# A change to a kernel

A Trainium2 kernel in Tile. Each change is traced through the code before it is run; then its result is given, and at the end why.

## The inputs

From the reference program:

~~~python
D_MODEL = 1024
BATCH = 1
SEQ = 512
DEPTH = 2
D_PLE = 256
HEAD_DIM = 64
N_HEADS_SGU = 4
N_HEADS_RET = 6
N_HEADS_FOX = 6
W_SGU = N_HEADS_SGU * HEAD_DIM
W_RET = N_HEADS_RET * HEAD_DIM
W_FOX = N_HEADS_FOX * HEAD_DIM
D_MIX = W_SGU + W_RET + W_FOX
CHUNK = 128
D_FF = 4 * D_MODEL
CONV_WIDTH = 3
ROPE_BASE = 10000.0
RMS_EPS = 1e-6
IN_SPLIT_SIZES = (W_SGU, W_SGU, W_RET, W_RET, W_RET, W_RET, W_FOX, W_FOX, W_FOX, N_HEADS_FOX)
N_IN = sum(IN_SPLIT_SIZES)
IN_SPLIT_POINTS = tuple(int(v) for v in np.cumsum(IN_SPLIT_SIZES)[:-1])
kernel_name = "hymba_style_sgu_retention_fox_block"
_drawn_inputs = setup_inputs
def setup_inputs(seed: int = 0) -> dict:
    key = jax.random.key(seed)
    ks = jax.random.split(key, 24)
    f32 = jnp.float32
    def nrm(k, shape, scale):
        return jax.random.normal(k, shape, f32) * scale
    def gain(k, shape):
        return 1.0 + 0.05 * jax.random.normal(k, shape, f32)
    return {
        "x": nrm(ks[0], (BATCH, SEQ, D_MODEL), 1.0),
        "p": nrm(ks[1], (DEPTH, BATCH, SEQ, D_PLE), 1.0),
        "positions": jnp.broadcast_to(jnp.arange(SEQ, dtype=jnp.int32)[None, :], (BATCH, SEQ)),
        "mix_pre_g": gain(ks[2], (DEPTH, D_MODEL)),
        "w_in": nrm(ks[3], (DEPTH, D_MODEL, N_IN), D_MODEL ** -0.5),
        "sgu_v_g": gain(ks[4], (DEPTH, N_HEADS_SGU, HEAD_DIM)),
        "sgu_w": nrm(ks[5], (DEPTH, N_HEADS_SGU, CHUNK, CHUNK), CHUNK ** -0.5),
        "sgu_b": 1.0 + 0.01 * jax.random.normal(ks[6], (DEPTH, N_HEADS_SGU, CHUNK), f32),
        "fox_b_f": 3.0 + 0.5 * jax.random.normal(ks[7], (DEPTH, N_HEADS_FOX), f32),
        "w_o": nrm(ks[8], (DEPTH, D_MIX, D_MODEL), D_MIX ** -0.5),
        "mix_post_g": gain(ks[9], (DEPTH, D_MODEL)),
        "ffn_pre_g": gain(ks[10], (DEPTH, D_MODEL)),
        "w_gate": nrm(ks[11], (DEPTH, D_MODEL, D_FF), D_MODEL ** -0.5),
        "w_up": nrm(ks[12], (DEPTH, D_MODEL, D_FF), D_MODEL ** -0.5),
        "conv_w": nrm(ks[13], (DEPTH, CONV_WIDTH, D_FF), CONV_WIDTH ** -0.5),
        "conv_b": nrm(ks[14], (DEPTH, D_FF), 0.01),
        "w_down": nrm(ks[15], (DEPTH, D_FF, D_MODEL), D_FF ** -0.5),
        "ffn_post_g": gain(ks[16], (DEPTH, D_MODEL)),
        "ple_pre_g": gain(ks[17], (DEPTH, D_MODEL)),
        "w_ple_gate": nrm(ks[18], (DEPTH, D_MODEL, D_MODEL), D_MODEL ** -0.5),
        "w_ple_proj": nrm(ks[19], (DEPTH, D_PLE, D_MODEL), D_PLE ** -0.5),
        "ple_post_g": gain(ks[20], (DEPTH, D_MODEL)),
    }
def setup_inputs(seed=0):
    import zlib
    import numpy as np
    out = dict(_drawn_inputs(seed))
    spreads = {}
    factors = {'sgu_v_g': 94.059, 'sgu_b': 200.0, 'conv_b': 8.0, 'ple_pre_g': 4.199, 'fox_b_f': 26.28}
    for name, (base, spread) in spreads.items():
        noise = np.random.default_rng([zlib.crc32(name.encode()), seed]).standard_normal(out[name].shape)
        drawn = base * np.exp(spread * noise) if base else spread * noise
        out[name] = __import__('jax').numpy.asarray(drawn.astype(out[name].dtype))
    for name, factor in factors.items():
        out[name] = (out[name] * factor).astype(out[name].dtype)
    return out
~~~

## The kernel

This version passes the check below. Lines that stand in the diff are not repeated here, as marked.

~~~python
# ... lines 1 to 5 stand in the diff
F32 = mybir.dt.float32
F32R = mybir.dt.float32r
BF16 = mybir.dt.bfloat16
I32 = mybir.dt.int32
AF = mybir.ActivationFunctionType
ALU = mybir.AluOpType
AX = mybir.AxisListType
P = 128
D = 1024
S = 512
NCH = 4
DEPTH = 2
KB = 8
DFF = 4096
NIN = 3206
EPS = 1e-6
# ... lines 22 to 27 stand in the diff
    left = Decimal("6.28318530717958647692528676655900576839433879875021")
    parts = []
    for k in range(4):
        m, e = math.frexp(float(left))
        q = math.floor(m * 64) / 64 if k < 3 else m
        c = float(np.float32(math.ldexp(q, e)))
        parts.append(c)
        left -= Decimal(c)
    parts.append(float(np.float32(float(left))))
    return parts
def constants():
    idx = np.arange(P, dtype=np.float64)
    lg = np.log(1.0 - 2.0 ** (-5.0 - np.arange(6, dtype=np.float64)))
    diff = idx[None, :] - idx[:, None]
    decay = np.where(diff >= 0, np.exp(lg[:, None, None] * np.maximum(diff, 0.0)), 0.0) / 8.0
    qdec = np.exp(lg[:, None] * (idx + 1.0))
    kdec = np.exp(lg[:, None] * (P - 1.0 - idx)) / 8.0
    cd = np.exp(lg * P)
    hf = np.repeat(np.arange(2), 64)
    c = {}
    c["ident"] = np.eye(P)
    c["decay"] = decay.transpose(1, 0, 2).reshape(P, 6 * P)
    c["qdec"] = np.stack([qdec[2 * p + hf] for p in range(3)], 1).reshape(P, 3 * P)
    c["kdec"] = kdec.T
    c["cd"] = np.stack([cd[2 * p + hf] for p in range(3)], 1)
    c["invf"] = (10000.0 ** (-np.arange(32, dtype=np.float64) / 32))[np.arange(P) % 32][:, None]
    c["cum"] = np.concatenate([(idx[:, None] <= idx[None, :]).astype(np.float64), np.ones((P, 384))], 1)
    c["mask"] = np.where(idx[None, :] <= idx[:, None], 0.0, -1e30)
# ... lines 56 to 82 stand in the diff
    ident = const("ident")
    invf = const("invf")
    posi = wk("posi", dt=I32)
    G.dma_start(out=posi, in_=a["positions"][0:1, :].to_broadcast([P, S]))
    mask = wk("mask", (P, P))
    G.dma_start(out=mask, in_=a["c_mask"])
    decay = const("decay")
    qdec = const("qdec")
# ... lines 91 to 102 stand in the diff
        V.tensor_copy(ang, posi)
        V.tensor_scalar(out=ang, in0=ang, scalar1=invf[:, 0:1], scalar2=None, op0=ALU.mult)
        V.tensor_scalar(out=n, in0=ang, scalar1=float(1.0 / (2.0 * np.pi)), scalar2=ROUND, op0=ALU.mult, op1=ALU.add)
        V.tensor_scalar(out=n, in0=n, scalar1=-ROUND, scalar2=None, op0=ALU.add)
        for part in two_pi_parts():
            V.scalar_tensor_tensor(out=ang, in0=n, scalar=-part, in1=ang, op0=ALU.mult, op1=ALU.add)
        V.tensor_scalar(out=ang, in0=ang, scalar1=3.1415925, scalar2=-3.1415925, op0=ALU.min, op1=ALU.max)
        A.activation(sinT, ang, AF.Sin)
        V.scalar_tensor_tensor(out=n, in0=ang, scalar=-1.0, in1=ang, op0=ALU.mult, op1=ALU.max)
        V.tensor_scalar(out=n, in0=n, scalar1=-1.0, scalar2=float(np.pi / 2), op0=ALU.mult, op1=ALU.add)
        A.activation(cosT, n, AF.Sin)
    def rstd(parts, n, width=1, eng=None):
        e = eng or V
        vh = small("vh", width)
        if len(parts) == 2:
            e.tensor_tensor(out=vh, in0=parts[0], in1=parts[1], op=ALU.add)
            src = vh
        else:
            src = parts[0]
        e.tensor_scalar(out=vh, in0=src, scalar1=0.5 / n, scalar2=0.5 * EPS, op0=ALU.mult, op1=ALU.add)
        y = small("y", width)
        yi = y.bitcast(I32)
        e.tensor_scalar(out=yi, in0=vh.bitcast(I32), scalar1=1, scalar2=None, op0=ALU.logical_shift_right)
        e.tensor_scalar(out=yi, in0=yi, scalar1=-1, scalar2=MAGIC, op0=ALU.mult, op1=ALU.add)
        t = small("t", width)
        for _ in range(3):
            if width == 1:
                e.tensor_scalar(out=t, in0=y, scalar1=y[:, 0:1], scalar2=vh[:, 0:1], op0=ALU.mult, op1=ALU.mult)
                e.tensor_scalar(out=y, in0=t, scalar1=1.5, scalar2=y[:, 0:1], op0=ALU.subtract, op1=ALU.mult)
            else:
                e.tensor_tensor(out=t, in0=y, in1=y, op=ALU.mult)
                e.tensor_tensor(out=t, in0=t, in1=vh, op=ALU.mult)
# ... lines 135 to 146 stand in the diff
        r = rstd([ss], D)
        for hf in range(2):
            cs = slice(hf * 512, hf * 512 + 512)
            h = wk("h")
            V.scalar_tensor_tensor(out=h, in0=x[:, c, cs], scalar=r[:, 0:1], in1=g[:, cs], op0=ALU.mult, op1=ALU.mult)
            ps = bank("hps")
            for k in range(4):
                T.transpose(ps[:, k * P:(k + 1) * P], h[:, k * P:(k + 1) * P], ident)
            pv = ps.rearrange("p (k t) -> p k t", k=4)
            ks, ts = slice(hf * 4, hf * 4 + 4), slice(c * P, c * P + P)
            split(hT[:, 0, ks, ts], hT[:, 1, ks, ts], pv)
    def post_chunk(c, halves, g):
        ss, fg = [], []
        for hf, src in enumerate(halves):
            s1 = small("s1", 1)
            A.activation(junk()[:, 0:512], src, AF.Square, accum_out=s1)
            f = wk("fg")
            V.tensor_tensor(out=f, in0=src, in1=g[:, hf * 512:hf * 512 + 512], op=ALU.mult)
            ss.append(s1)
            fg.append(f)
        r = rstd(ss, D)
        for hf in range(2):
# ... lines 169 to 180 stand in the diff
            split(t[:, 0, :], t[:, 1, :], raw[:, hf * 512:hf * 512 + 512])
            ts.append(t)
        return lambda k, i: ts[k // 4][:, i, (k % 4) * P:(k % 4) * P + P]
    def tm_units(w, row, col, n, nk):
        units = []
        for k in range(0, nk, 2):
# ... lines 187 to 193 stand in the diff
                units.append(t)
        return units
    def mm3(ps, l_hi, l_lo, r_hi, r_lo, first, last):
        T.matmul(ps, lhsT=l_hi, rhs=r_hi, start=first, stop=False)
        T.matmul(ps, lhsT=l_hi, rhs=r_lo, start=False, stop=False)
        T.matmul(ps, lhsT=l_lo, rhs=r_hi, start=False, stop=last)
    def tm_mm(ps, act, k, c, u, n, first, last):
        ts = slice(c * P, c * P + P)
        mm3(ps[:, 0:n], act[:, 0, k, ts], act[:, 1, k, ts], u[:, 0, 0:n], u[:, 1, 0:n], first, last)
    def fm_mm(ps, act, w, t0, t1):
        for k in range(KB):
            mm3(ps[:, t0:t1], w(k, 0), w(k, 1), act[:, 0, k, t0:t1], act[:, 1, k, t0:t1], k == 0, k == KB - 1)
    def tm_chunk_major(act, units, n, done):
        nk = len(units)
        for c in range(NCH):
            ps = bank()
            for k in range(nk):
                tm_mm(ps, act, k, c, units[k], n, k == 0, k == nk - 1)
            done(c, ps)
    def to_concat(cc, blk, o):
        ps = bank("cps")
        for c in range(NCH):
            T.transpose(ps[:, c * P:(c + 1) * P], o[:, c * P:(c + 1) * P], ident)
# ... lines 217 to 238 stand in the diff
        ps = bank("sbps")
# ... lines 240 to 246 stand in the diff
        def uv_done(c, ps):
            A.activation(au[:, c, :], ps[:, 0:256], AF.Gelu_apprx_tanh)
            A.activation(av[:, c, :], ps[:, 256:512], AF.Gelu_apprx_tanh)
        tm_chunk_major(hT, tm_units(w_in, 0, C_U, 512, KB), 512, uv_done)
        tm_chunk_major(hT, tm_units(w_in, 0, C_RV, 384, KB), 384, lambda c, ps: V.tensor_copy(rv[:, c, :], ps[:, 0:384]))
        ss = small("ss16", 16, bufs=2)
        for hf in range(2):
            sq = wk("sq")
            src = a16[:, 1536 + hf * 512:1536 + hf * 512 + 512]
            A.activation(sq, src, AF.Square)
            V.tensor_reduce(out=ss[:, hf * 8:hf * 8 + 8], in_=sq.rearrange("p (g d) -> p g d", d=64), axis=AX.X, op=ALU.add)
        r16 = rstd([ss], 64, 16)
        for c in range(NCH):
            v3 = av[:, c, :].rearrange("p (h d) -> p h d", h=4)
            V.tensor_tensor(out=v3, in0=v3, in1=r16[:, c * 4:c * 4 + 4].unsqueeze(2).to_broadcast([P, 4, 64]), op=ALU.mult)
            V.tensor_tensor(out=av[:, c, :], in0=av[:, c, :], in1=gv, op=ALU.mult)
        oa = [wk("oa") for _ in range(2)]
        for c2 in range(2):
            ps = bank("sps")
            pv = ps.rearrange("p (c h d) -> p c h d", c=2, h=4)
            for c in range(2):
                for h in range(4):
                    T.matmul(pv[:, c, h, :], lhsT=wT[:, h * P:(h + 1) * P], rhs=av[:, c2 * 2 + c, h * 64:h * 64 + 64], start=True, stop=True)
            for h in range(4):
                ov = oa[h // 2].rearrange("p (c s d) -> p c s d", c=NCH, s=2)
                V.scalar_tensor_tensor(
                    out=ov[:, c2 * 2:c2 * 2 + 2, h % 2, :], in0=pv[:, :, h, :], scalar=bT[:, h:h + 1],
                    in1=au[:, c2 * 2:c2 * 2 + 2, h * 64:h * 64 + 64], op0=ALU.add, op1=ALU.mult)
        for b in range(2):
            to_concat(cc, b, oa[b])
        tm_chunk_major(hT, tm_units(w_in, 0, C_RG, 384, KB), 384, lambda c, ps: A.activation(sg[:, c, :], ps[:, 0:384], AF.Silu))
        lf = small("lf", 24)
        lfv = lf.rearrange("p (c h) -> p c h", c=NCH)
        def fv_done(c, ps):
            A.copy(fv[:, c, :], ps[:, 0:384])
            V.tensor_tensor(out=lfv[:, c, :], in0=ps[:, 384:390], in1=fb, op=ALU.add)
        tm_chunk_major(hT, tm_units(w_in, 0, C_FV, 390, KB), 390, fv_done)
        e, z, z2, q = (small(n, 24) for n in ("e", "z", "z2", "q"))
        V.scalar_tensor_tensor(out=e, in0=lf, scalar=-1.0, in1=lf, op0=ALU.mult, op1=ALU.max)
        A.activation(e, e, AF.Exp, scale=-1.0)
        V.tensor_scalar(out=z, in0=e, scalar1=2.0, scalar2=None, op0=ALU.add)
        V.reciprocal(z, z)
        V.tensor_tensor(out=z, in0=z, in1=e, op=ALU.mult)
        V.tensor_tensor(out=z2, in0=z, in1=z, op=ALU.mult)
        V.tensor_scalar(out=q, in0=z2, scalar1=1.0 / 17, scalar2=None, op0=ALU.mult)
        for d in (15, 13, 11, 9, 7, 5, 3):
            V.scalar_tensor_tensor(out=q, in0=q, scalar=1.0 / d, in1=z2, op0=ALU.add, op1=ALU.mult)
        V.scalar_tensor_tensor(out=q, in0=q, scalar=1.0, in1=z, op0=ALU.add, op1=ALU.mult)
        V.tensor_scalar(out=lf, in0=lf, scalar1=0.0, scalar2=None, op0=ALU.min)
        V.scalar_tensor_tensor(out=lf, in0=q, scalar=-2.0, in1=lf, op0=ALU.mult, op1=ALU.add)
        if dbg:
            dbg(f"lf{l}", lf)
        ps = bank("cumps")
        for c in range(NCH):
            T.matmul(ps[0:6, c * P:512], lhsT=lfv[:, c, :], rhs=cum[:, 0:512 - c * P], start=c == 0, stop=c == NCH - 1)
        A.copy(cst[:, 0, :], ps[0:6, :])
        V.memset(cst[:, 1, :], 1.0)
        A.mul(cst[:, 2, :], ps[0:6, :], -1.0)
        def fox_proj(p):
            tiles = []
            for i, c0 in enumerate((C_FQ, C_FK)):
                w = fm_unit(w_in, c0 + p * P)
                ps = bank("fps")
                fm_mm(ps, hT, w, 0, S)
                for s in range(2):
                    t = wk("fq" if i == 0 else "fk")
                    if i == 0:
                        A.mul(t[0:64, :], ps[s * 64:s * 64 + 64, :], 0.125)
                    else:
                        A.copy(t[0:64, :], ps[s * 64:s * 64 + 64, :])
                    h = 2 * p + s
                    G.dma_start(out=t[64:66, :], in_=cst[h:h + 1, i:i + 2, :])
                    tiles.append(t)
            return tiles
        def fox_attend(p, tiles):
            o = wk("fo")
            ov = o.rearrange("p (c s d) -> p c s d", c=NCH, s=2)
            for s in range(2):
                h = 2 * p + s
                q, k = tiles[s], tiles[2 + s]
                nm, den = small("nm", 4), small("den", 4)
                ops = bank("ops")
                for c in range(NCH):
                    n = (c + 1) * P
                    ps = bank("sps")
                    T.matmul(ps[:, 0:n], lhsT=q[0:66, c * P:n], rhs=k[0:66, 0:n], start=True, stop=False)
                    T.matmul(ps[:, c * P:n], lhsT=ident_b, rhs=mask_b, start=False, stop=True)
                    V.tensor_reduce(out=nm[:, c:c + 1], in_=ps[:, 0:n], axis=AX.X, op=ALU.max, negate=True)
                    e = wk("pe")
                    A.activation(e[:, 0:n], ps[:, 0:n], AF.Exp, bias=nm[:, c:c + 1], accum_out=den[:, c:c + 1])
                    tp = bank("tps")
                    for j in range(c + 1):
                        T.transpose(tp[:, j * P:(j + 1) * P], e[:, j * P:(j + 1) * P], ident)
                    et = wk("pt")
                    (A.copy if c % 2 else V.tensor_copy)(et[:, 0:n], tp[:, 0:n])
                    for j in range(c + 1):
                        T.matmul(ops[:, c * 64:c * 64 + 64], lhsT=et[:, j * P:(j + 1) * P], rhs=fv[:, j, h * 64:h * 64 + 64], start=j == 0, stop=j == c)
                V.reciprocal(den, den)
                V.tensor_tensor(out=ov[:, :, s, :], in0=ops[:, 0:256].rearrange("p (c d) -> p c d", c=NCH), in1=den.unsqueeze(2).to_broadcast([P, NCH, 64]), op=ALU.mult)
            to_concat(cc, 5 + p, o)
        def ret_proj(p):
            res = []
            for c0 in (C_RQ, C_RK):
                w = fm_unit(w_in, c0 + p * P)
                ps = bank("rps")
                fm_mm(ps, hT, w, 0, S)
                r, m = wk("rr"), wk("rm")
                for s in (0, 64):
                    A.mul(r[s:s + 32, :], ps[s + 32:s + 64, :], -1.0)
                    A.copy(r[s + 32:s + 64, :], ps[s:s + 32, :])
                V.tensor_tensor(out=m, in0=ps, in1=cosT, op=ALU.mult)
                V.tensor_tensor(out=r, in0=r, in1=sinT, op=ALU.mult)
                V.tensor_tensor(out=m, in0=m, in1=r, op=ALU.add)
                res.append(m)
            return res
        def ret_core(p, q, k):
            inn = []
            for s in range(2):
                fs = slice(s * 64, s * 64 + 64)
                ps = bank("ips")
                for c in range(NCH):
                    T.matmul(ps[:, c * P:(c + 1) * P], lhsT=k[fs, c * P:(c + 1) * P], rhs=q[fs, c * P:(c + 1) * P], start=True, stop=True)
                t = wk("inn")
                h = 2 * p + s
                V.tensor_tensor(out=t.rearrange("p (c t) -> p c t", c=NCH), in0=ps.rearrange("p (c t) -> p c t", c=NCH),
                                in1=decay[:, h * P:(h + 1) * P].unsqueeze(1).to_broadcast([P, NCH, P]), op=ALU.mult)
                inn.append(t)
            ps = bank("kps")
            for c in range(NCH - 1):
                T.transpose(ps[:, c * P:(c + 1) * P], k[:, c * P:(c + 1) * P], ident)
            kt = wk("kt")
            for s in range(2):
                h = 2 * p + s
                kv = kt[:, 0:384].rearrange("p (c s d) -> p c s d", c=3, s=2)[:, :, s, :]
                V.tensor_scalar(out=kv, in0=ps[:, 0:384].rearrange("p (c s d) -> p c s d", c=3, s=2)[:, :, s, :], scalar1=kdec[:, h:h + 1], scalar2=None, op0=ALU.mult)
            qd = wk("qd")
            V.tensor_tensor(out=qd.rearrange("p (c t) -> p c t", c=NCH), in0=q.rearrange("p (c t) -> p c t", c=NCH),
                            in1=qdec[:, p * P:(p + 1) * P].unsqueeze(1).to_broadcast([P, NCH, P]), op=ALU.mult)
            kvp = bank("kvps")
            for c in range(NCH - 1):
                for s in range(2):
                    h = 2 * p + s
                    T.matmul(kvp[s * 64:s * 64 + 64, c * 64:c * 64 + 64], lhsT=kt[:, c * P + s * 64:c * P + s * 64 + 64], rhs=rv[:, c, h * 64:h * 64 + 64], start=True, stop=True)
            R = wk("R")
            V.tensor_copy(R[:, 0:64], kvp[:, 0:64])
            for c in (1, 2):
                V.scalar_tensor_tensor(out=R[:, c * 64:c * 64 + 64], in0=R[:, c * 64 - 64:c * 64], scalar=cd[:, p:p + 1], in1=kvp[:, c * 64:c * 64 + 64], op0=ALU.mult, op1=ALU.add)
            ops = [bank("rops") for _ in range(2)]
            for c in range(NCH):
                for s in range(2):
                    h = 2 * p + s
                    fs = slice(s * 64, s * 64 + 64)
                    dst = ops[s][:, c * 64:c * 64 + 64]
                    T.matmul(dst, lhsT=inn[s][:, c * P:(c + 1) * P], rhs=rv[:, c, h * 64:h * 64 + 64], start=True, stop=c == 0)
                    if c:
                        T.matmul(dst, lhsT=qd[fs, c * P:(c + 1) * P], rhs=R[fs, c * 64 - 64:c * 64], start=False, stop=True)
            sq = wk("rsq")
            for s in range(2):
                A.activation(sq[:, s * 256:s * 256 + 256], ops[s][:, 0:256], AF.Square)
            ss = small("ss8", 8, bufs=2)
            V.tensor_reduce(out=ss, in_=sq.rearrange("p (g d) -> p g d", d=64), axis=AX.X, op=ALU.add)
            r8 = rstd([ss], 64, 8)
            o = wk("ro")
            ov = o.rearrange("p (c s d) -> p c s d", c=NCH, s=2)
            sv = sg[:, :, p * P:(p + 1) * P].rearrange("p c (s d) -> p c s d", s=2)
            for s in range(2):
                V.tensor_tensor(out=ov[:, :, s, :], in0=ops[s][:, 0:256].rearrange("p (c d) -> p c d", c=NCH), in1=r8[:, s * 4:s * 4 + 4].unsqueeze(2).to_broadcast([P, NCH, 64]), op=ALU.mult)
            V.tensor_tensor(out=ov, in0=ov, in1=sv, op=ALU.mult)
            to_concat(cc, 2 + p, o)
        f0 = fox_proj(0)
        r0 = ret_proj(0)
        fox_attend(0, f0)
        f1 = fox_proj(1)
        ret_core(0, *r0)
        fox_attend(1, f1)
        r1 = ret_proj(1)
        f2 = fox_proj(2)
        ret_core(1, *r1)
        fox_attend(2, f2)
        r2 = ret_proj(2)
        ret_core(2, *r2)
        if dbg:
            dbg(f"cc{l}", cc.bitcast(F32))
        return cc
    def out_proj(l, cc, g, nxt):
        w = a["w_o"][l]
        order = (0, 1, 5, 6, 7, 2, 3, 4)
# ... lines 434 to 440 stand in the diff
                tm_mm(first[c], cc, k, c, u, 512, i == 0, i == KB - 1)
        def done(c, ps):
            post_chunk(c, (first[c], ps), g)
            nxt(c)
        tm_chunk_major(cc, tm_units(w, 0, 512, 512, KB), 512, done)
    def ffn(l, hT, g, nxt):
        cpar = wk("cpar")
        G.dma_start(out=cpar[0:96, 0:P], in_=a["conv_w"][l].rearrange("j (b f) -> (j b) f", f=P))
# ... lines 449 to 459 stand in the diff
                A.activation(cv, gps, AF.Identity, bias=cw[:, 3, B:B + 1], scale=cw[:, 2, B:B + 1])
                V.scalar_tensor_tensor(out=cv[:, 1:S], in0=gps[:, 0:S - 1], scalar=cw[:, 1, B:B + 1], in1=cv[:, 1:S], op0=ALU.mult, op1=ALU.add)
                V.scalar_tensor_tensor(out=cv[:, 2:S], in0=gps[:, 0:S - 2], scalar=cw[:, 0, B:B + 1], in1=cv[:, 2:S], op0=ALU.mult, op1=ALU.add)
                A.activation(cv, cv, AF.Gelu_apprx_tanh)
                V.tensor_tensor(out=cv, in0=cv, in1=ups, op=ALU.mult)
                split(act[:, 0, b, :], act[:, 1, b, :], cv)
            b = 0
            if q == 0:
                ws = []
                for b in range(2):
                    ws.append(fm_unit(a["w_gate"][l], b * P))
                    ws.append(fm_unit(a["w_up"][l], b * P))
                pss = [bank("gu") for _ in range(4)]
                for t0 in (0, 256):
                    for w, ps in zip(ws, pss):
                        fm_mm(ps, hT, w, t0, t0 + 256)
                finish(0, pss[0], pss[1])
                finish(1, pss[2], pss[3])
                b = 2
            while b < KB:
                col = (q * KB + b) * P
                w = fm_unit(a["w_gate"][l], col)
                gps = bank("gps")
                fm_mm(gps, hT, w, 0, S)
                w = fm_unit(a["w_up"][l], col)
                ups = bank("ups")
                fm_mm(ups, hT, w, 0, S)
                finish(b, gps, ups)
                b += 1
            wd = a["w_down"][l]
            for hf in range(2):
                cs = slice(hf * 512, hf * 512 + 512)
                if q == 3 and hf == 1:
                    def done(c, ps):
                        V.tensor_tensor(out=facc[:, c, 512:1024], in0=ps, in1=facc[:, c, 512:1024], op=ALU.add)
                        post_chunk(c, (facc[:, c, 0:512], facc[:, c, 512:1024]), g)
                        nxt(c)
                    tm_chunk_major(act, tm_units(wd, q * 1024, 512, 512, KB), 512, done)
                    continue
                units = tm_units(wd, q * 1024, hf * 512, 512, KB)
                banks = [bank("dn") for _ in range(NCH)]
                for k in range(KB):
                    for c in range(NCH):
                        tm_mm(banks[c], act, k, c, units[k], 512, k == 0, k == KB - 1)
                for c in range(NCH):
                    if q == 0:
                        A.copy(facc[:, c, cs], banks[c])
                    else:
                        V.tensor_tensor(out=facc[:, c, cs], in0=banks[c], in1=facc[:, c, cs], op=ALU.add)
    def ple_embed(l):
        pT = [wk("pT", (P, 512), F32R) for _ in range(4)]
        for c2 in range(2):
            pr = wk("pr")
            prv = pr.rearrange("p (c n) -> p c n", c=2)
            G.dma_start(out=prv, in_=a["p"][l, 0, c2 * 256:c2 * 256 + 256, :].rearrange("(c p) n -> p c n", p=P))
            for k in range(2):
                ps = bank("pps")
                for c in range(2):
# ... lines 518 to 524 stand in the diff
                ps = bank("eps")
                ts = slice(c * P, c * P + P)
                for k in range(2):
                    mm3(ps, pT[2 * k][:, ts], pT[2 * k + 1][:, ts], units[k][:, 0, :], units[k][:, 1, :], k == 0, k == 1)
                A.copy(e[:, c, hf * 512:hf * 512 + 512], ps)
        return e
    def ple(l, hT, e, g, nxt):
        w = a["w_ple_gate"][l]
        sums = {}
        for hf in range(2):
            cs = slice(hf * 512, hf * 512 + 512)
            def done(c, ps):
                sgm = wk("sgm")
                A.activation(sgm, ps, AF.Sigmoid)
                V.tensor_tensor(out=e[:, c, cs], in0=e[:, c, cs], in1=sgm, op=ALU.mult)
                if hf:
                    post_chunk(c, (e[:, c, 0:512], e[:, c, 512:1024]), g)
                    nxt(c)
            tm_chunk_major(hT, tm_units(w, 0, hf * 512, 512, KB), 512, done)
    ov = out[0].rearrange("(c p) d -> p c d", p=P)
    hT = new_hT()
    for c in range(NCH):
        norm_chunk(c, g_first, hT)
    rotary_tables()
    for l in range(DEPTH):
        cc = mixers(l, hT)
        g_post, g_pre = gain("mix_post_g", l), gain("ffn_pre_g", l)
        hT = new_hT()
        out_proj(l, cc, g_post, lambda c: norm_chunk(c, g_pre, hT))
        if dbg:
            dbg(f"x1_{l}", x)
        g_post, g_pre2 = gain("ffn_post_g", l), gain("ple_pre_g", l)
        hT2 = None
        holder = {}
        def after_ffn(c):
            if "h" not in holder:
                holder["h"] = new_hT()
            norm_chunk(c, g_pre2, holder["h"])
        ffn(l, hT, g_post, after_ffn)
        if dbg:
            dbg(f"x2_{l}", x)
        e = ple_embed(l)
        g_post = gain("ple_post_g", l)
        if l + 1 < DEPTH:
            g_pre3 = gain("mix_pre_g", l + 1)
            nh = {}
            def after_ple(c):
                if "h" not in nh:
                    nh["h"] = new_hT()
                norm_chunk(c, g_pre3, nh["h"])
# ... lines 575 to 588 stand in the diff
    for n, v in given.items():
# ... lines 590 to 596 stand in the diff
    return r.results[0]["out_0_dram"]
~~~

## The check

Each version is built for the chip and then run in the instruction-level simulator with its race detector on. The run must end, and the outputs must be finite and agree with the reference within bounds. A version can fail by a data race, a semaphore race, a deadlock, NaN or inf, wrong values, a read of memory that it has not written, or a refusal by the build. The simulator fills memory that was never written with NaN and refuses most reads of bytes that still belong to an earlier tile. Tile gives a tile its slot at its first write; tiles of one tag take their slots in the order in which the code first writes them, while other ready work may be reordered; a deadlock over slots is found when the kernel is built. The race detector takes semaphore waits and drains, with what follows from them, as order. Queue order serves between TensorE's matmuls and transposes, except in the row-tile case below; on another engine it does not order a compute instruction's write after an earlier compute instruction's read, whatever the distance. It also counts as data races, when nothing orders them, two engines on one PSUM bank and 32-partition quadrant, reads included; two matmuls from different row tiles of one tiling mode into one bank and quadrant; and two Pool instructions in which different Q7 cores both read or both write the same 16 partitions, the cores being counted from each operand's start partition. A wait on an engine's compute instruction covers its earlier compute instructions. Most reads of SBUF or PSUM bytes last written under another tensor's name are refused, padding included.

## Change 1, to the kernel above

~~~diff
--- before.py
+++ after.py
@@ -1,5 +1,6 @@
 from contextlib import ExitStack
 import numpy as np
+import concourse.bacc as bacc
 import concourse.bass as bass
 import concourse.tile as tile
 from concourse import mybir
@@ -22,6 +23,222 @@
 C_U, C_V, C_RQ, C_RK, C_RV, C_RG, C_FQ, C_FK, C_FV, C_FF = 0, 256, 512, 896, 1280, 1664, 2048, 2432, 2816, 3200
 MAGIC = 0x5F3759DF - (1 << 22) - (1 << 31)
 ROUND = 12582912.0
+class Plan:
+    HOP = 90
+    RATE = {"PE": 2.4, "ACT": 1.4, "DVE": 0.96, "POOL": 0.5}
+    FIXED = {"PE": 4, "ACT": 160, "DVE": 68, "POOL": 100, "SP": 60}
+    def __init__(self):
+        self.ops = []
+        self.tiles = {}
+        self.real = {}
+        self.scratch = bacc.Bacc("TRN2", target_bir_lowering=False, num_devices=1)
+    def pool(self, pool, psum=False):
+        def tile_(shape, dt, tag, name, bufs):
+            key = f"t{len(self.tiles)}"
+            self.tiles[key] = [tag, bufs, [], psum, lambda: pool.tile(shape, dt, tag=tag, name=name, bufs=bufs), dt]
+            return self.scratch.dram_tensor(key, shape, dt, kind="Internal").ap()
+        return tile_
+    def map(self, v):
+        if not isinstance(v, bass.AP) or v.tensor.name not in self.tiles:
+            return v
+        key = v.tensor.name
+        if key not in self.real:
+            self.real[key] = self.tiles[key][4]()
+        t = self.real[key]
+        if v.dtype != self.tiles[key][5]:
+            t = t.bitcast(v.dtype)
+        return bass.AP(t.tensor, v.offset, v.ap)
+    def engine(self, name, eng):
+        plan = self
+        class Engine:
+            def __getattr__(self, method):
+                def record(*args, **kw):
+                    plan.record(name, getattr(eng, method), method, args, kw)
+                return record
+        return Engine()
+    @staticmethod
+    def region(ap):
+        dims = [tuple(d) for d in ap.ap]
+        step, parts = dims[0]
+        p0, f0 = divmod(ap.offset, step) if step else (0, ap.offset)
+        runs = [(f0, f0 + 1)]
+        for st, n in reversed(dims[1:]):
+            if st == 0 or n == 1:
+                continue
+            lo, hi = runs[0]
+            if len(runs) == 1 and st <= hi - lo:
+                runs = [(lo, hi + st * (n - 1))]
+            else:
+                runs = [(a + i * st, b + i * st) for i in range(n) for a, b in runs]
+        return p0, p0 + parts, runs
+    @staticmethod
+    def overlap(a, b):
+        if a[0] >= b[1] or b[0] >= a[1]:
+            return False
+        return any(x0 < y1 and y0 < x1 for x0, x1 in a[2] for y0, y1 in b[2])
+    def record(self, engine, fn, method, args, kw):
+        i = len(self.ops)
+        outs, ins = [], []
+        first = True
+        for k, v in [(None, v) for v in args] + list(kw.items()):
+            if not isinstance(v, bass.AP):
+                continue
+            is_out = k in ("out", "accum_out") or (k is None and first)
+            if k is None:
+                first = False
+            (outs if is_out else ins).append(v)
+        deps, news, used = set(), [], []
+        for aps, write in ((ins, False), (outs, True)):
+            for ap in aps:
+                name = ap.tensor.name
+                if name not in self.tiles:
+                    continue
+                t = self.tiles[name]
+                used.append(name)
+                if not t[2]:
+                    news.append(name)
+                r = self.region(ap)
+                for j, w, q in t[2]:
+                    if (write or w) and j != i and j not in deps and self.overlap(r, q):
+                        deps.add(j)
+                t[2].append((i, write, r))
+        self.ops.append((engine, fn, args, kw, deps, news, used, self.cost(engine, method, outs, ins, kw), i))
+    def cost(self, engine, method, outs, ins, kw):
+        if "dma" in method:
+            n = 4.0
+            for d in outs[0].shape:
+                n *= d
+            return self.FIXED["SP"], n
+        n = 1
+        for d in outs[0].shape[1:]:
+            n *= d
+        if method in ("tensor_reduce",):
+            n = 1
+            for d in ins[0].shape[1:]:
+                n *= d
+        c = self.FIXED[engine]
+        if engine == "PE":
+            if method == "transpose":
+                return 108, 0
+            dt = kw["lhsT"].dtype
+            if dt == F32R:
+                return max(n, 256) / 2.4 + 2, 0
+            return n * (4 if dt == F32 else 1) / 2.4 + 4, 0
+        rate = self.RATE[engine]
+        if method == "reciprocal":
+            rate /= 8
+        if engine == "DVE" and method in ("tensor_copy",) and not self.tiles[ins[0].tensor.name][3]:
+            rate *= 2
+        return c + n / rate, 0
+    def issue(self):
+        import heapq
+        ops = self.ops
+        n = len(ops)
+        left = [0] * n
+        users = [[] for _ in range(n)]
+        for i, o in enumerate(ops):
+            left[i] = len(o[4])
+            for j in o[4]:
+                users[j].append(i)
+        uses = {}
+        for o in ops:
+            for t in set(o[6]):
+                uses[t] = uses.get(t, 0) + 1
+        fifo, slots = {}, {}
+        for o in ops:
+            for t in o[5]:
+                tag, bufs = self.tiles[t][0], self.tiles[t][1]
+                fifo.setdefault(tag, []).append(t)
+                slots.setdefault(tag, [0] * bufs)
+        head = {tag: 0 for tag in fifo}
+        ready_at = [0.0] * n
+        names = ("PE", "ACT", "DVE", "POOL", "SP")
+        free = {e: 0.0 for e in names}
+        waiting = {e: [] for e in names}
+        ready = {e: [] for e in names}
+        done_at = [0.0] * n
+        dma_free = 0.0
+        order = []
+        parked = {}
+        taken = {}
+        finish = []
+        def offer(i, now):
+            o = ops[i]
+            at = ready_at[i]
+            new = [t for t in dict.fromkeys(o[6]) if t not in taken]
+            for t in new:
+                tag = self.tiles[t][0]
+                if fifo[tag][head[tag]] != t or not slots[tag]:
+                    parked.setdefault(tag, []).append(i)
+                    return
+            for t in new:
+                tag = self.tiles[t][0]
+                taken[t] = max(at, heapq.heappop(slots[tag]))
+                head[tag] += 1
+            at = max([at, now] + [taken[t] for t in o[6]])
+            heapq.heappush(waiting[o[0]], (at, o[8], i))
+            for t in new:
+                unpark(self.tiles[t][0], now)
+        def unpark(tag, now):
+            for k in sorted(parked.pop(tag, [])):
+                offer(k, now)
+        def complete(i, now):
+            for t in set(ops[i][6]):
+                uses[t] -= 1
+                if not uses[t]:
+                    tag = self.tiles[t][0]
+                    heapq.heappush(slots[tag], now)
+                    unpark(tag, now)
+            for j in users[i]:
+                if ops[i][0] != "PE" or ops[j][0] != "PE":
+                    release(j, now)
+        def release(j, now):
+            left[j] -= 1
+            ready_at[j] = max(ready_at[j], now)
+            if not left[j]:
+                offer(j, now)
+        for i in range(n):
+            if not left[i]:
+                offer(i, 0.0)
+        now = 0.0
+        while len(order) < n:
+            progress = False
+            for e in names:
+                while waiting[e] and waiting[e][0][0] <= now:
+                    _, pr, i = heapq.heappop(waiting[e])
+                    heapq.heappush(ready[e], (pr, i))
+                if ready[e] and free[e] <= now:
+                    _, i = heapq.heappop(ready[e])
+                    busy, nbytes = ops[i][7]
+                    free[e] = now + busy
+                    end = now + busy + self.HOP
+                    if nbytes:
+                        dma_free = max(dma_free, now + 700) + nbytes / 330.0
+                        end = dma_free + 1400
+                    order.append(i)
+                    heapq.heappush(finish, (end, i))
+                    if e == "PE":
+                        for j in users[i]:
+                            if ops[j][0] == "PE":
+                                release(j, now + busy)
+                    progress = True
+            if progress:
+                continue
+            nxt = [finish[0][0]] if finish else []
+            for e in names:
+                if ready[e]:
+                    nxt.append(free[e])
+                elif waiting[e]:
+                    nxt.append(max(free[e], waiting[e][0][0]))
+            t = min(x for x in nxt)
+            now = max(now, t)
+            while finish and finish[0][0] <= now:
+                _, i = heapq.heappop(finish)
+                complete(i, now)
+        self.span = now
+        for i in order:
+            o = ops[i]
+            o[1](*[self.map(v) for v in o[2]], **{k: self.map(v) for k, v in o[3].items()})
 def two_pi_parts():
     import math
     from decimal import Decimal
@@ -56,27 +273,30 @@
     return {k: np.ascontiguousarray(v.astype(np.float32)) for k, v in c.items()}
 def body(ctx, tc, a, out, dbg=None):
     nc = tc.nc
-    V, A, G, T = nc.vector, nc.scalar, nc.gpsimd, nc.tensor
+    plan = Plan()
+    V, A, G, T, SY = (plan.engine(n, e) for n, e in (
+        ("DVE", nc.vector), ("ACT", nc.scalar), ("POOL", nc.gpsimd), ("PE", nc.tensor), ("SP", nc.sync)))
     cp = ctx.enter_context(tc.tile_pool(name="cp", bufs=1))
     wp = ctx.enter_context(tc.tile_pool(name="wp", bufs=1))
     pp = ctx.enter_context(tc.tile_pool(name="pp", bufs=8, space=bass.MemoryType.PSUM))
+    cpt, wpt, ppt = plan.pool(cp), plan.pool(wp), plan.pool(pp, True)
     def bank(name="ps"):
-        return pp.tile([P, 512], F32, tag="ps", name=name)
+        return ppt([P, 512], F32, tag="ps", name=name, bufs=8)
     def wk(name, shape=(P, 512), dt=F32):
-        return wp.tile(list(shape), dt, tag="wk", name=name, bufs=11)
+        return wpt(list(shape), dt, tag="wk", name=name, bufs=11)
     def small(name, n, dt=F32, bufs=4):
-        return wp.tile([P, n], dt, tag=f"{name}_{n}", name=name, bufs=bufs)
+        return wpt([P, n], dt, tag=f"{name}_{n}", name=name, bufs=bufs)
     def const(name, q=G):
         ap = a["c_" + name]
-        t = cp.tile(list(ap.shape), F32, name="k_" + name)
+        t = cpt(list(ap.shape), F32, tag="k_" + name, name="k_" + name, bufs=1)
         q.dma_start(out=t, in_=ap)
         return t
-    x = cp.tile([P, NCH, D], F32, name="x")
+    x = cpt([P, NCH, D], F32, tag="x", name="x", bufs=1)
     xv = a["x"][0].rearrange("(c p) d -> p c d", p=P)
     for c in range(NCH):
-        nc.sync.dma_start(out=x[:, c, :], in_=xv[:, c, :])
+        SY.dma_start(out=x[:, c, :], in_=xv[:, c, :])
     def gain(name, l):
-        t = wp.tile([P, D], F32, tag="gbc", name=f"{name}{l}", bufs=2)
+        t = wpt([P, D], F32, tag="gbc", name=f"{name}{l}", bufs=2)
         G.dma_start(out=t, in_=a[name][l:l + 1, :].to_broadcast([P, D]))
         return t
     g_first = gain("mix_pre_g", 0)
@@ -91,12 +311,12 @@
     kdec = const("kdec")
     cd = const("cd")
     cum = const("cum")
-    ident_b = cp.tile([P, P], BF16, name="ident_b")
-    mask_b = cp.tile([P, P], BF16, name="mask_b")
+    ident_b = cpt([P, P], BF16, tag="ident_b", name="ident_b", bufs=1)
+    mask_b = cpt([P, P], BF16, tag="mask_b", name="mask_b", bufs=1)
     V.tensor_copy(ident_b, ident)
     V.tensor_copy(mask_b, mask)
-    sinT = cp.tile([P, S], F32, name="sinT")
-    cosT = cp.tile([P, S], F32, name="cosT")
+    sinT = cpt([P, S], F32, tag="sinT", name="sinT", bufs=1)
+    cosT = cpt([P, S], F32, tag="cosT", name="cosT", bufs=1)
     def rotary_tables():
         ang = wk("ang")
         n = wk("angn")
@@ -135,12 +355,12 @@
                 e.scalar_tensor_tensor(out=y, in0=t, scalar=1.5, in1=y, op0=ALU.subtract, op1=ALU.mult)
         return y
     def junk():
-        return wp.tile([P, D], BF16, tag="junk", name="junk", bufs=1)
+        return wpt([P, D], BF16, tag="junk", name="junk", bufs=1)
     def split(dst_hi, dst_lo, src):
         A.copy(dst_hi, src)
         V.tensor_tensor(out=dst_lo, in0=src, in1=dst_hi.bitcast(F32), op=ALU.subtract)
     def new_hT():
-        return wp.tile([P, 2, KB, S], F32R, tag="hT", name="hT")
+        return wpt([P, 2, KB, S], F32R, tag="hT", name="hT", bufs=1)
     def norm_chunk(c, g, hT):
         ss = small("ss", 1)
         A.activation(junk(), x[:, c, :], AF.Square, accum_out=ss)
@@ -169,12 +389,12 @@
             cs = slice(hf * 512, hf * 512 + 512)
             V.scalar_tensor_tensor(out=x[:, c, cs], in0=fg[hf], scalar=r[:, 0:1], in1=x[:, c, cs], op0=ALU.mult, op1=ALU.add)
     def raw_tile():
-        return wp.tile([P, 1024], F32, tag="raw", name="raw", bufs=3)
+        return wpt([P, 1024], F32, tag="raw", name="raw", bufs=3)
     def whl_tile():
-        return wp.tile([P, 2, 512], F32R, tag="whl", name="whl", bufs=8)
+        return wpt([P, 2, 512], F32R, tag="whl", name="whl", bufs=8)
     def fm_unit(w, col):
         raw = raw_tile()
-        nc.sync.dma_start(out=raw.rearrange("p (k n) -> p k n", k=KB), in_=w[:, col:col + P].rearrange("(k p) n -> p k n", p=P))
+        SY.dma_start(out=raw.rearrange("p (k n) -> p k n", k=KB), in_=w[:, col:col + P].rearrange("(k p) n -> p k n", p=P))
         ts = []
         for hf in range(2):
             t = whl_tile()
@@ -187,7 +407,7 @@
             raw = raw_tile()
             rv = raw.rearrange("p (k n) -> p k n", k=2)
             r0 = row + k * P
-            nc.sync.dma_start(out=rv[:, :, 0:n], in_=w[r0:r0 + 2 * P, col:col + n].rearrange("(k p) n -> p k n", p=P))
+            SY.dma_start(out=rv[:, :, 0:n], in_=w[r0:r0 + 2 * P, col:col + n].rearrange("(k p) n -> p k n", p=P))
             for j in range(2):
                 t = whl_tile()
                 split(t[:, 0, 0:n], t[:, 1, 0:n], rv[:, j, 0:n])
@@ -217,22 +437,22 @@
         split(cc[:, 0, blk, :], cc[:, 1, blk, :], ps)
     def mixers(l, hT):
         w_in = a["w_in"][l]
-        big = wp.tile([P, 4096], F32, tag="big", name="mixb")
-        a16 = wp.tile([P, 4096], F32, tag="a16", name="mixa")
+        big = wpt([P, 4096], F32, tag="big", name="mixb", bufs=1)
+        a16 = wpt([P, 4096], F32, tag="a16", name="mixa", bufs=1)
         rv = big[:, 0:1536].rearrange("p (c n) -> p c n", c=NCH)
         sg = big[:, 1536:3072].rearrange("p (c n) -> p c n", c=NCH)
         au = big[:, 3072:4096].rearrange("p (c n) -> p c n", c=NCH)
         fv = a16[:, 0:1536].rearrange("p (c n) -> p c n", c=NCH)
         av = a16[:, 1536:2560].rearrange("p (c n) -> p c n", c=NCH)
         cst = a16[0:6, 2560:4096].rearrange("p (r t) -> p r t", r=3)
-        cc = wp.tile([P, 2, KB, S], F32R, tag="act", name="cc")
+        cc = wpt([P, 2, KB, S], F32R, tag="act", name="cc", bufs=1)
         wn = wk("sguw")
         G.dma_start(out=wn.rearrange("p (h s) -> p h s", h=4), in_=a["sgu_w"][l].rearrange("h t s -> t h s"))
         G.affine_select(out=wn, in_=wn, pattern=[[0, 4], [-1, P]], compare_op=ALU.is_ge, fill=0.0, base=0, channel_multiplier=1)
         ps = bank("wtps")
         for h in range(4):
             T.transpose(ps[:, h * P:(h + 1) * P], wn[:, h * P:(h + 1) * P], ident)
-        wT = wp.tile([P, 512], F32, tag="wT", name="wT")
+        wT = wpt([P, 512], F32, tag="wT", name="wT", bufs=1)
         A.copy(wT, ps)
         sb = wk("sgub", (P, P))
         G.dma_start(out=sb[0:4, :], in_=a["sgu_b"][l])
@@ -240,7 +460,7 @@
         T.transpose(ps[:, 0:4], sb[0:4, :], ident[0:4, 0:4])
         bT = small("bT", 4, bufs=2)
         V.tensor_copy(bT, ps[:, 0:4])
-        gv = wp.tile([P, 256], F32, tag="gv", name="gv")
+        gv = wpt([P, 256], F32, tag="gv", name="gv", bufs=1)
         G.dma_start(out=gv, in_=a["sgu_v_g"][l].rearrange("h d -> (h d)").unsqueeze(0).to_broadcast([P, 256]))
         fb = small("fb", 6, bufs=2)
         G.dma_start(out=fb, in_=a["fox_b_f"][l:l + 1, :].to_broadcast([P, 6]))
@@ -434,7 +654,7 @@
         first = [bank("wo0") for _ in range(NCH)]
         for i, k in enumerate(order):
             raw = raw_tile()
-            nc.sync.dma_start(out=raw[:, 0:512], in_=w[k * P:(k + 1) * P, 0:512])
+            SY.dma_start(out=raw[:, 0:512], in_=w[k * P:(k + 1) * P, 0:512])
             u = whl_tile()
             split(u[:, 0, :], u[:, 1, :], raw[:, 0:512])
             for c in range(NCH):
@@ -449,11 +669,11 @@
         G.dma_start(out=cpar[96:128, 0:P], in_=a["conv_b"][l].rearrange("(b f) -> b f", f=P))
         ps = bank("cpps")
         T.transpose(ps[:, 0:P], cpar[:, 0:P], ident)
-        cw = wp.tile([P, 4, 32], F32, tag="cw", name="cw")
+        cw = wpt([P, 4, 32], F32, tag="cw", name="cw", bufs=1)
         V.tensor_copy(cw, ps[:, 0:P].rearrange("p (j b) -> p j b", j=4))
-        facc = wp.tile([P, NCH, D], F32, tag="big", name="facc")
+        facc = wpt([P, NCH, D], F32, tag="big", name="facc", bufs=1)
         for q in range(4):
-            act = wp.tile([P, 2, KB, S], F32R, tag="act", name="act")
+            act = wpt([P, 2, KB, S], F32R, tag="act", name="act", bufs=1)
             def finish(b, gps, ups):
                 B = q * KB + b
                 cv = wk("cv")
@@ -518,7 +738,7 @@
                     T.transpose(ps[:, c * P:(c + 1) * P], prv[:, c, k * P:(k + 1) * P], ident)
                 ts = slice(c2 * 256, c2 * 256 + 256)
                 split(pT[2 * k][:, ts], pT[2 * k + 1][:, ts], ps[:, 0:256])
-        e = wp.tile([P, NCH, D], F32, tag="a16", name="e")
+        e = wpt([P, NCH, D], F32, tag="a16", name="e", bufs=1)
         for hf in range(2):
             units = tm_units(a["w_ple_proj"][l], 0, hf * 512, 512, 2)
             for c in range(NCH):
@@ -575,14 +795,14 @@
             ple(l, holder["h"], e, g_post, after_ple)
             hT = nh["h"]
         else:
-            ple(l, holder["h"], e, g_post, lambda c: nc.sync.dma_start(out=ov[:, c, :], in_=x[:, c, :]))
+            ple(l, holder["h"], e, g_post, lambda c: SY.dma_start(out=ov[:, c, :], in_=x[:, c, :]))
+    plan.issue()
 _INS = ["x", "p", "positions", "mix_pre_g", "w_in", "sgu_v_g", "sgu_w", "sgu_b", "fox_b_f", "w_o", "mix_post_g",
         "ffn_pre_g", "w_gate", "w_up", "conv_w", "conv_b", "w_down", "ffn_post_g", "ple_pre_g", "w_ple_gate",
         "w_ple_proj", "ple_post_g"]
 def kernel(**inputs):
-    import concourse.bacc as _bacc
     from concourse.bass_utils import run_bass_kernel_spmd as _run
-    nc = _bacc.Bacc("TRN2", target_bir_lowering=False, num_devices=1)
+    nc = bacc.Bacc("TRN2", target_bir_lowering=False, num_devices=1)
     arrays, aps = {}, {}
     given = {n: np.ascontiguousarray(inputs[n]) for n in _INS}
     given.update({"c_" + n: v for n, v in constants().items()})
@@ -590,7 +810,7 @@
         arrays[f"in_{n}_dram"] = v
         aps[n] = nc.dram_tensor(f"in_{n}_dram", v.shape, mybir.dt.from_np(v.dtype), kind="ExternalInput").ap()
     out = nc.dram_tensor("out_0_dram", (1, S, D), F32, kind="ExternalOutput").ap()
-    with tile.TileContext(nc) as tc:
+    with tile.TileContext(nc, linearize=True) as tc:
         with ExitStack() as ctx:
             body(ctx, tc, aps, out)
     r = _run(nc, [arrays], core_ids=[0])
~~~

### Trace

1. The diff, hunk by hunk.
 - Import of `bacc`.
 - New `Plan`: symbolic tiles on a scratch DRAM handle, recorded ops, a simulated schedule, then replay.
 - `V, A, G, T, SY` become recorders.
 - `bank`, `wk`, `small`, `const`, `x`, `gain`, the bf16 constants, `sinT` and `cosT` go through `cpt/wpt/ppt`, with explicit tags and bufs (ps 8, wk 11, gbc 2, the rest as before or 1).
 - `junk`, `hT`, `raw` (3), `whl` (8), `big`, `a16`, `act`, `wT`, `gv`, `cw`, `facc`, `e` likewise.
 - `nc.sync` DMAs become `SY`.
 - `plan.issue()` ends `body`; `TileContext(nc, linearize=True)`.
 No shape, index or operand of an instruction changes. What changes is the order of instructions.

2. Are outputs and inputs classified correctly? `is_out = k in ("out", "accum_out") or (k is None and first)`. `T.matmul(ps, lhsT=..)`, `T.transpose(ps, ..)`, `A.activation(junk(), x.., accum_out=ss)`, `V.memset(cst[..],1.0)` and `V.reciprocal(den, den)` all put the destination first. `bias=nm[..]` and `scalar=bT[..]` fall to `ins`. An in-place op logs the read first, and `j != i` avoids a self edge. Closed.

3. Does `region` miss an overlap? For `cst[h:h+1, i:i+2, :]` with h=3, i=1: offset 3*4096+2560+512, step 4096, so p0=3, f0=3072, and the run grows to (3072,4096). For `ov[:, :, s, :]`, step 128 exceeds the 64-wide run, so four runs result. A zero step is skipped. A `[P,1]` tile has step 1 and divmod gives f0=0. Bitcasts used are all 4-byte to 4-byte, so units agree; the bf16 tiles are never bitcast. Every earlier overlapping access gives an edge when one of the two writes. RAW, WAR and WAW on bytes are complete.

4. Does replay address correctly? `bass.AP(t.tensor, v.offset, v.ap)` uses the real tile of the same shape, whose row length equals the scratch row. `t.bitcast(v.dtype)` restores F32R to F32 and F32 to I32. Each key makes one real tile, so a read and its write share a name. Costs index only existing keys: `tensor_copy` inputs are all tiles, and `FIXED`/`RATE` cover the engines used.

5. Can the plan run out of slots? The first unissued op has all its deps issued, and its new tile is the head of its fifo. Tight case, `ple` at hf=1: `after_ple(0)` wants a new hT while chunks 1 to 3 still read the old one, bufs=1. The split parks, holding banks hps0a and hps0b. Chunks 1 and 2 add four more; chunk 3's matmul bank is the seventh of 8. Its matmuls end the old hT, which frees the slot. Elsewhere `tm_units` takes 8 whl for 8 slots, four `fm_unit` calls take 8, and wk in `ret_core` peaks at f1's 4 plus q, k, 2 inn, kt and qd, which is 10 of 11. Closed.

6. Can the issued order deadlock in Tile? A tile is taken in the plan only after all uses of the slot's last owner completed, so those uses precede it in `order`. At each first write the live tiles of the tag number fewer than bufs. Program order is therefore feasible with a free-pool allocator. The passing code already holds r0 tiles across sixteen pe/pt tiles, so slots do not rotate.

7. Is byte overlap enough for PSUM? The Trainium skill's PSUM page says a first matmul clears the written bits of the whole bank on its quadrants, and a later non-start matmul then overwrites. The plan has no edge between disjoint columns of one bank. Places with several accumulation groups in a bank: fox `ops`, `rops`, and the q==0 `gu` halves. Single-matmul groups and transposes cannot be hurt by a later clear.

8. `cumps`: c=1 writes 128:512, overlapping c=0's 0:512, so edges order them.

9. Fox `ops`: group c has c+1 matmuls from one `et`. Can group 3 be open when group 2 starts? The ps fifo is sps2, tps2, sps3. tps2 is taken only after exp 2, so sps3's QK, its reduce, exp, transposes and copy all follow. That trails copy 2 by well over a microsecond. While a group runs, the next matmul is released at `now + busy`, exactly when PE is free, and has the lower index. Order holds.

10. `rops`: the start matmul of c needs only `inn` and `rv`; the second needs `qd` and R. No edge stops c=2's start before c=1's second. Timing in the plan's own numbers, t=0 at the end of the second kv on DVE:
 - kvps, six at 110.7 ns, run from -178 to 486.
 - qd ends at 601; the R copy takes 135 and completes at 826.
 - c=0 ends at 707, c1s0 start at 818. Its second is not ready, so PE takes c1s1's start, in the other bank, until 929.
 - Then c1s0's second (R ready since 826), c1s1's second until 1150, c2s0's start until 1261. R for c=2 is complete at 1051. c=3 starts near 1590, R at 1276.
 No start slips in front of a pending second in the same bank, though the margin is one matmul.

11. Could a 600 ns DVE op enter the gap at 736 to 826 and delay R? With R at about 1560, c3s0's start would issue at 1372, and on a chip c2s0 would lose its inner part. Candidates: fox_attend(1) reduces wait behind the ret `cps` bank in the ps fifo, which needs `ro`. Weight splits remain; the last whl slot freed by the f1 projection is refilled about 1.7 to 2.4 µs after it, before inn1 and kv. Other whl slots are full by then. The gap appears empty, for ret_core(0), (1) and (2) alike, by estimate rather than proof.

12. `gu` halves: starts at k==0 for columns 0:256 and 256:512 of one bank. The gu banks come after chunk 3's hps banks in the fifo, so hT is nearly complete; weights for `ws` are split while chunk 3 runs. Index order then finishes each first half (24 matmuls) before the second. No partial first half is left waiting.

13. Races: semaphores still come from Tile, which orders same-bank engine pairs. Row tiles at 0 and 64 stay in separate banks (`ops[s]`, `ips` per s), and every reused bank has had a reader between. The `linearize` argument's internals are not printed; by name it keeps traced order, which step 6 shows feasible.

14. Weighing: dependencies, addresses and slots close. The riskiest access is `T.matmul(dst, lhsT=qd[fs..], .. start=False, stop=True)` against the next c's `start=True`, with no edge; it is kept right by index priority `heapq.heappush(ready[e], (pr, i))` and the fifo test `fifo[tag][head[tag]] != t`. If that estimate fails, wrong values follow on a chip, by the PSUM page. The forecast is a pass with that reserve.

Verdict before the run: it passes the check (chance of passing: 66 in 100).

### Result

The version passed the check.

## Why change 1 passed

A near version deadlocked:

~~~text
DeadlockException: Deadlock detected!
Tile mixa_99 (needed by I-100, InstMemset from kernel.py::241) is waiting for a slot of tag 'a16' of pool 'wp' (bufs=1); all of that tag's slots are held by mixa_64.
Tile ffn_post_g0_2543 (needed by I-2544, InstDMACopy from kernel.py::241) is waiting for a slot of tag 'gbc' of pool 'wp' (bufs=2); all of that tag's slots are held by ffn_pre_g0_268, mix_post_g0_103.
Tile fk_999 (needed by I-1000, InstDMACopy from kernel.py::241) is waiting for a slot of tag 'wk' of pool 'wp' (bufs=11); all of that tag's slots are held by cpar_105, cpar_109, fk_992, fk_994, fk_997, fq_978, fq_980, fq_982, fq_985, fq_987, fq_989.
[cut]
~~~

From that version to this one:

~~~diff
--- before.py
+++ after.py
@@ -161,22 +161,22 @@
         order = []
         parked = {}
+        taken = {}
         finish = []
         def offer(i, now):
             o = ops[i]
             at = ready_at[i]
-            for t in o[5]:
+            new = [t for t in dict.fromkeys(o[6]) if t not in taken]
+            for t in new:
                 tag = self.tiles[t][0]
-                if fifo[tag][head[tag]] != t:
+                if fifo[tag][head[tag]] != t or not slots[tag]:
                     parked.setdefault(tag, []).append(i)
                     return
-                if not slots[tag]:
-                    parked.setdefault(tag, []).append(i)
-                    return
-            for t in o[5]:
+            for t in new:
                 tag = self.tiles[t][0]
-                at = max(at, heapq.heappop(slots[tag]))
+                taken[t] = max(at, heapq.heappop(slots[tag]))
                 head[tag] += 1
-            heapq.heappush(waiting[o[0]], (max(at, now), o[8], i))
-            for t in o[5]:
+            at = max([at, now] + [taken[t] for t in o[6]])
+            heapq.heappush(waiting[o[0]], (at, o[8], i))
+            for t in new:
                 unpark(self.tiles[t][0], now)
         def unpark(tag, now):
@@ -811,5 +811,5 @@
         aps[n] = nc.dram_tensor(f"in_{n}_dram", v.shape, mybir.dt.from_np(v.dtype), kind="ExternalInput").ap()
     out = nc.dram_tensor("out_0_dram", (1, S, D), F32, kind="ExternalOutput").ap()
-    with tile.TileContext(nc, linearize=False) as tc:
+    with tile.TileContext(nc, linearize=True) as tc:
         with ExitStack() as ctx:
             body(ctx, tc, aps, out)
~~~

The riskiest place is a tile whose pieces are written by independent instructions. `V.memset(cst[:, 1, :], 1.0)` depends on nothing, yet it is not the first recorded writer of its `a16` tile.

The near version's `offer` tested only `o[5]`, the tiles for which an op was recorded first. Such a memset could therefore be issued with no slot claimed, while Tile grants the slot at the real first write. The message shows it: `mixa_99`, needed by I-100, an InstMemset, waits while `mixa_64` holds the only `a16` slot; this is likely layer 1's memset issued at the start. Both cpar tiles, `cpar_105` and `cpar_109`, already hold `wk` slots, likely through the independent `cpar[96:128, 0:P]` DMAs. With three fk and six fq tiles they fill all 11.

Here `new = [t for t in dict.fromkeys(o[6]) if t not in taken]` makes whichever user is issued first claim the slot. `if fifo[tag][head[tag]] != t or not slots[tag]:` parks it until its turn. Slots return only when every recorded use has completed, so the emitted order fits each tag's bufs. `linearize=True`, by its name, keeps that order in Tile. No run separates the two edits. The rule that decides is slot at first write, from the check; the message confirms it.

On a chip. No chip run of this version is shown, and a pass in the simulator leaves that open.

The trace in hindsight. The forecast was right. Step 6 decided it: a plan tile is taken only after the slot's last owner finished. It never tested a first issued writer that is not the first recorded one, which is the near version's fault.

Step 5 is false where "`ret_core` peaks at f1's 4 plus q, k, 2 inn, kt and qd, which is 10 of 11": it leaves out R, which can be live with kt, since its copy needs only `kvp[:, 0:64]`, and it counts k, whose last transposes must complete before kt is first written. With f1's 4, q, 2 inn, kt, qd and R the sum is 4+1+2+1+1+1 = 10, so the total stands by a different list.

Steps 9 to 12 rest on estimated timing, step 11 admittedly; step 13 guesses `linearize` from its name. The pass settles, for the simulator, the doubts on `rops` order and slots.

To carry over. When a planner reorders recorded instructions and models tile slots, check that the slot is claimed by whichever write is issued first, not by the write recorded first; look for independent writes to other parts of the same tile.
